# A change to a kernel

A Trainium2 kernel in Tile for eight cores. Each change is traced through the code before it is run; then its result is given, and at the end why.

## The inputs

From the reference program:

~~~python
D_MODEL = 1024
BATCH = 1
SEQ = 1024
DEPTH = 1
N_HEADS = 16
HEAD_DIM = 64
ATTN_WIDTH = N_HEADS * HEAD_DIM
KV_LATENT = 128
IDX_HEADS = 8
IDX_DIM = 64
TOPK_MAX = 256
Q_BLOCK = 128
RNN_WIDTH = 1024
RNN_BLOCKS = 16
RNN_BLOCK_DIM = RNN_WIDTH // RNN_BLOCKS
CONV_WIDTH = 4
LRU_C = 8.0
NORM_EPS = 1e-6
SPLITS = (ATTN_WIDTH, KV_LATENT, IDX_HEADS * IDX_DIM, IDX_DIM, IDX_HEADS, ATTN_WIDTH, RNN_WIDTH, RNN_WIDTH, 2 * D_MODEL)
IN_WIDTH = sum(SPLITS)
kernel_name = 'hybrid_dsa_rglru_gated_block'
_drawn_inputs = setup_float32
def setup_float32(seed: int = 0) -> dict:
    key = jax.random.key(0)
    ks = jax.random.split(key, 24)
    f32 = jnp.float32
    def nrm(k, shape, scale):
        return jax.random.normal(k, shape, f32) * scale
    u = jax.random.uniform(ks[20], (DEPTH, RNN_WIDTH), f32, minval=0.9, maxval=0.999)
    return {
        'x': jax.random.normal(ks[0], (BATCH, SEQ, D_MODEL), f32),
        'norm_gain': 1.0 + nrm(ks[1], (DEPTH, D_MODEL), 0.01),
        'w_in': nrm(ks[2], (DEPTH, D_MODEL, IN_WIDTH), D_MODEL ** -0.5),
        'b_merge': nrm(ks[3], (DEPTH, 2 * D_MODEL), 0.01),
        'kv_norm_gain': 1.0 + nrm(ks[4], (DEPTH, KV_LATENT), 0.01),
        'w_uk': nrm(ks[5], (DEPTH, N_HEADS, KV_LATENT, HEAD_DIM), KV_LATENT ** -0.5),
        'w_uv': nrm(ks[6], (DEPTH, N_HEADS, KV_LATENT, HEAD_DIM), KV_LATENT ** -0.5),
        'idx_ln_gain': 1.0 + nrm(ks[7], (DEPTH, IDX_DIM), 0.01),
        'idx_ln_bias': nrm(ks[8], (DEPTH, IDX_DIM), 0.01),
        'w_attn_proj': nrm(ks[9], (DEPTH, ATTN_WIDTH, D_MODEL), ATTN_WIDTH ** -0.5),
        'conv_w': nrm(ks[10], (DEPTH, CONV_WIDTH, RNN_WIDTH), CONV_WIDTH ** -0.5),
        'conv_b': nrm(ks[11], (DEPTH, RNN_WIDTH), 0.01),
        'w_rg_a': nrm(ks[12], (DEPTH, RNN_BLOCKS, RNN_BLOCK_DIM, RNN_BLOCK_DIM), RNN_BLOCK_DIM ** -0.5),
        'b_rg_a': nrm(ks[13], (DEPTH, RNN_WIDTH), 0.01),
        'w_rg_x': nrm(ks[14], (DEPTH, RNN_BLOCKS, RNN_BLOCK_DIM, RNN_BLOCK_DIM), RNN_BLOCK_DIM ** -0.5),
        'b_rg_x': nrm(ks[15], (DEPTH, RNN_WIDTH), 0.01),
        'lru_lambda': jnp.log(u) - jnp.log1p(-u),
        'w_rnn_proj': nrm(ks[16], (DEPTH, RNN_WIDTH, D_MODEL), RNN_WIDTH ** -0.5),
        'w_out': nrm(ks[17], (DEPTH, D_MODEL, D_MODEL), D_MODEL ** -0.5),
        'final_norm_gain': 1.0 + nrm(ks[18], (D_MODEL,), 0.01),
    }
def setup_float32(seed=0):
    import zlib
    import numpy as np
    out = dict(_drawn_inputs(seed))
    spreads = {}
    factors = {'norm_gain': 3.038,
     'b_merge': 25.393,
     'kv_norm_gain': 8.0,
     'idx_ln_gain': 4.535,
     'idx_ln_bias': 6.169,
     'conv_b': 8.0,
     'b_rg_a': 64.0,
     'b_rg_x': 64.0,
     'final_norm_gain': 33.701}
    for name, (base, spread) in spreads.items():
        noise = np.random.default_rng([zlib.crc32(name.encode()), seed]).standard_normal(out[name].shape)
        drawn = base * np.exp(spread * noise) if base else spread * noise
        out[name] = __import__('jax').numpy.asarray(drawn.astype(out[name].dtype))
    for name, factor in factors.items():
        out[name] = (out[name] * factor).astype(out[name].dtype)
    return out
def setup_inputs():
    return {k: jnp.asarray(v).astype(jnp.bfloat16) for k, v in setup_float32(0).items()}
~~~

## The kernel

This version passes the check below. Parts that the changes do not touch are left out, as marked.

~~~python
from statistics import NormalDist
import ml_dtypes
import numpy as np
import concourse.bass as bass
import concourse.tile as tile
from concourse import mybir
from concourse.libnrt import (
    TRN2_NUM_CORES_PER_NODE,
    PhysicalAddress,
    get_dma_mask_from_physical,
    logical_to_physical_core_id,
)
from concourse.kernels.custom_comms.mesh import (
    tile_mesh_allgather_device,
    tile_mesh_alltoall_device,
)
AF = mybir.ActivationFunctionType
ALU = mybir.AluOpType
AX = mybir.AxisListType
BF = mybir.dt.bfloat16
F32 = mybir.dt.float32
HF = mybir.dt.float16
WSC = 16.0
GROUPS = [list(range(8))]
ALL = ("core_a", "core_b", "hbm")
H = 16
NEG = -1.0e30
KMAX = 256
N_COUNT = 5
K = 4
TV = 29
CNEG = -1.0e15
OFF_Q, OFF_A, OFF_G, OFF_XR, OFF_GR, OFF_M = 0, 1024, 1736, 2760, 3784, 4808
NA = 712
def input_shard_spec():
    return {
        "conv_w": (None, None, ALL),
        "conv_b": (None, ALL),
        "w_rg_a": (None, ALL, None, None),
        "b_rg_a": (None, ALL),
        "w_rg_x": (None, ALL, None, None),
        "b_rg_x": (None, ALL),
        "lru_lambda": (None, ALL),
    }
# ... lines 45 to 64 left out
def kernel(tc, ins, outs):
# ... lines 66 to 73 left out
    with ExitStack() as es:
# ... lines 75 to 80 left out
        def psA(name):
            return ps.tile([128, 1024], F32, tag="A", bufs=2, name=name)
        def psB(name):
            return ps.tile([128, 512], F32, tag="B", bufs=4, name=name)
        def psT(name, dt=HF):
            return ps.tile([128, 8, 128], dt, tag="B", bufs=4, name=name)
        identf = const.tile([128, 128], F32, name="identf")
        nc.gpsimd.iota(identf[:], pattern=[[1, 128]], base=0, channel_multiplier=-1,
                       allow_small_or_imprecise_dtypes=True)
        rga = const.tile([128, 2, 128], BF, name="rga")
        nc.gpsimd.memset(rga[:], 0.0)
        wA = wp.tile([128, 8, NA], BF, tag="wA", name="wA")
        xo = const.tile([128, 1024], BF, name="xo")
        gB = const.tile([128, 1024], BF, tag="gB", name="gB")
        nc.scalar.dma_start(out=gB[:], in_=ins["norm_gain"][0].partition_broadcast(128))
        for b, q in enumerate((nc.sync, nc.scalar)):
            q.dma_start(out=xo[64 * b:64 * b + 64, :], in_=x[bass.ds(pid * 64 + 512 * b, 64), :])
        nc.scalar.preload_act_table_set("natural_log_exp_and_others")
        for d0, c0, c1 in ((0, 0, 128), (128, 640, 712)):
            nc.sync.dma_start(out=wA[:, :, d0:d0 + c1 - c0], in_=w_in[:, :, OFF_A + c0:OFF_A + c1])
        prow2 = const.tile([16, 128], BF, name="prow2")
        def brow(name, ap, n):
            t = const.tile([128, n], BF, name=name)
            nc.sync.dma_start(out=t[:], in_=ap.partition_broadcast(128))
            return t
# ... lines 106 to 109 left out
        bmr = const.tile([16, 128], BF, name="bmr")
        nc.sync.dma_start(out=bmr[:], in_=ins["b_merge"][0].rearrange("(k p) -> k p", p=128))
        tv = const.tile([128, TV], F32, name="tv")
# ... lines 113 to 117 left out
        wR = wp.tile([128, 2, 8, 128], BF, tag="wR", name="wR")
        srow = const.tile([2, 1152], BF, name="srow")
        hbm = const.tile([128, 16], F32, name="hbm")
        identb = const.tile([128, 128], BF, name="identb")
        id4 = const.tile([128, 128], BF, name="id4")
        ident = const.tile([128, 128], HF, name="ident")
        eps = const.tile([128, 2], F32, name="eps")
        nc.vector.memset(eps[:, 0:1], 1e-6)
        nc.vector.memset(eps[:, 1:2], 1e-30)
        junk = big.tile([128, 1024], HF, name="junk")
        def rsq(out, in_, n, scale=1.0):
            t = sm.tile([128, 16], F32, tag="powt", name="powt")
            nc.scalar.activation(out=t[:, :n], in_=in_, func=AF.Ln, scale=scale, bias=eps[:, 0:1])
            nc.scalar.activation(out=out, in_=t[:, :n], func=AF.Exp, scale=-0.5)
        def rms_rows(src, name):
            ss = sm.tile([128, 1], F32, tag="ss", name=name + "ss")
            nc.scalar.activation(out=junk[:], in_=src, func=AF.Square, accum_out=ss[:])
            rs = sm.tile([128, 1], F32, tag="rs", name=name + "rs")
            rsq(rs[:], ss[:], 1, 1.0 / 1024)
            return rs
        cols = const.tile([128, 16], F32, name="cols")
        W = {}
        def wload(name, src):
            t = wp.tile([128, 8, 1024], BF, tag="W", bufs=4, name=name)
            nc.sync.dma_start(out=t[:], in_=src)
            W[name] = t
        wuk = wp.tile([128, 16, 64], BF, name="wuk")
        wuv = wp.tile([128, 16, 64], BF, name="wuv")
        def LOADS():
# ... lines 147 to 159 left out
            R["fgB"] = const.tile([128, 1024], BF, tag="gB", name="fgB")
# ... lines 161 to 164 left out
        cbias = big.tile([128, 1024], F32, tag="f5", name="cbias")
        onesm = const.tile([128, 128], HF, name="onesm")
        io8 = const.tile([128, 8], F32, name="io8")
        lowm = const.tile([128, 1], F32, name="lowm")
        sgn = const.tile([128, 4], F32, name="sgn")
        thr = const.tile([128, 4], F32, name="thr")
        sel = const.tile([128, 2, 2, 64], BF, name="sel")
        def CBIAS():
            sio = big.tile([128, 1024], F32, tag="f1", name="sio")
            nc.gpsimd.iota(sio[:], pattern=[[1, 1024]], base=0, channel_multiplier=0,
                           allow_small_or_imprecise_dtypes=True)
            X["sio"] = sio
        def CBIAS2():
            sio = X["sio"]
            nc.vector.tensor_scalar(out=cbias[:], in0=sio[:], scalar1=tvec, scalar2=CNEG,
                                    op0=ALU.is_gt, op1=ALU.mult)
            nc.vector.scalar_tensor_tensor(out=cbias[:], in0=sio[:], scalar=-1e-9, in1=cbias[:],
                                           op0=ALU.mult, op1=ALU.add)
# ... lines 183 to 195 left out
        def AUGL():
            nc.gpsimd.tensor_scalar(out=id4[:], in0=identb[:], scalar1=4.0, scalar2=None, op0=ALU.mult)
        def IDENT():
            for t in (ident, identb, identf):
                nc.vector.tensor_scalar(out=t[:], in0=identf[:], scalar1=0.0, scalar2=None, op0=ALU.is_equal)
        def COLS2():
            ppt2 = ps.tile([128, 8], BF, tag="B", bufs=4, name="ppt2")
            nc.tensor.transpose(ppt2[:], prow2[0:8, :], identb[0:8, 0:8])
            nc.vector.tensor_copy(cols[:, 8:16], ppt2[:])
        ET = mybir.EngineType
        es.enter_context(tc.manual_schedule(engines={ET.PE, ET.DVE, ET.Activation, ET.Pool, ET.SP}))
        xoT = const.tile([128, 8, 128], HF, tag="xoT", name="xoT")
        xoTl = const.tile([128, 8, 128], HF, tag="xoTl", name="xoTl")
        X = {}
        R = {}
        def RMS():
            X["rs"] = rms_rows(xo[:], "o")
        def XN1():
            X["o"] = big.tile([128, 1024], F32, tag="f4", name="xn_o")
            nc.vector.tensor_tensor(out=X["o"][:], in0=xo[:], in1=gB[:], op=ALU.mult)
        def XN2():
            rs = X["rs"][:, 0:1]
            X["h"] = big.tile([128, 1024], HF, tag="b0", name="xn_h")
            X["l"] = big.tile([128, 1024], HF, tag="b1", name="xn_l")
            for b in range(2):
                sl = slice(512 * b, 512 * b + 512)
                nc.vector.tensor_scalar(out=X["h"][:, sl], in0=X["o"][:, sl], scalar1=rs, scalar2=None, op0=ALU.mult)
            for b in range(2):
                sl = slice(512 * b, 512 * b + 512)
                nc.vector.scalar_tensor_tensor(out=X["l"][:, sl], in0=X["o"][:, sl], scalar=rs, in1=X["h"][:, sl],
                                               op0=ALU.mult, op1=ALU.subtract)
        def OWT(n, b):
            t, src = ((xoT, X["h"]), (xoTl, X["l"]))[n]
            pt = ps.tile([128, 4, 128], HF, tag="B", bufs=4, name="pto")
            for k in range(4):
                nc.tensor.transpose(pt[:, k, :], src[:, (4 * b + k) * 128:(4 * b + k + 1) * 128], ident[:])
            (nc.vector.tensor_copy if n * b else nc.scalar.copy)(t[:, 4 * b:4 * b + 4, :], pt[:])
        xG = [big.tile([128, 8, 4, 128], HF, tag=f"X8{b}", name=f"xG{b}") for b in range(2)]
        kG = const.tile([128, 8, 256], HF, tag="kT0", name="kG")
        cG = const.tile([128, 8, 128], HF, name="cG")
        c_nat = const.tile([128, 8, 128], HF, name="c_nat")
        mine = const.tile([128, 2, 256], HF, name="mine")
        wi = const.tile([128, 8], F32, name="wi")
        rc = const.tile([128, 4], F32, name="rc")
        kmv = const.tile([128, 2], F32, name="kmv")
        k32 = const.tile([128, 64], F32, name="k32")
        kn = const.tile([128, 2, 2, 64], HF, name="kn")
        def keys(hf, n, o):
            return kG[o:o + 64, :, 128 * n + 64 * hf:128 * n + 64 * hf + 64]
        def KV():
            pz = X["pz"] = ps.tile([128, 512], F32, tag="A", bufs=2, name="pz")
            for n, t in enumerate((xoT, xoTl)):
                for k in range(8):
                    nc.tensor.matmul(pz[:, 0:200], t[:, k, :], wA[:, k, 0:200], start=n + k == 0, stop=n * k == 7)
        def KN():
            pz = X["pz"]
            bk = sm.tile([128, 6], F32, tag="bk", name="bk")
# ... lines 253 to 255 left out
            kt = const.tile([128, 64], F32, name="kt")
# ... lines 257 to 263 left out
        def KT():
            ptk = ps.tile([128, 2, 128], HF, tag="B", bufs=4, name="ptk")
            for n in range(2):
                nc.tensor.transpose(ptk[:, n, :], kn[:, n].rearrange("p a b -> p (a b)"), ident[:])
            nc.vector.tensor_copy(mine[:, 0], ptk[:].rearrange("p a b -> p (a b)"))
        def CN():
            pz = X["pz"]
            nc.scalar.activation(out=junk[:, 0:128], in_=pz[:, 0:128], func=AF.Square, accum_out=rc[:, 1:2])
            rsq(rc[:, 2:3], rc[:, 1:2], 1, 1.0 / 128)
            X["cn"] = sm.tile([128, 128], HF, tag="cn", name="cn")
            nc.vector.scalar_tensor_tensor(out=X["cn"][:], in0=pz[:, 0:128], scalar=rc[:, 2:3], in1=kvB[:],
                                           op0=ALU.mult, op1=ALU.mult)
            nc.vector.tensor_copy(wi[:], pz[:, 192:200])
        def CTR():
            ptc = ps.tile([128, 128], HF, tag="B", bufs=4, name="ptc")
            nc.tensor.transpose(ptc[:], X["cn"][:], ident[:])
            nc.scalar.copy(mine[:, 1, 0:128], ptc[:])
        def ends(n):
            return ((xG[0][:].rearrange("p r k t -> p r (k t)"), xoT[:, 0:4, :].rearrange("p k t -> p (k t)")),
                    (xG[1][:].rearrange("p r k t -> p r (k t)"), xoT[:, 4:8, :].rearrange("p k t -> p (k t)")),
                    (kG[:], mine[:, 0]), (cG[:], mine[:, 1, 0:128]))[n]
        def SEND(n):
            dst, src = ends(n)
            X["cc"].remote_dma_broadcast_einops(dst, src, remote_sem=X["cc"].sems[n], repeat="R p f -> S p R f")
        def RECV(n):
            X["cc"].wait_inc(X["cc"].sems[n], 16, acquire=[ends(n)[0]])
        cT = const.tile([128, 1024], HF, name="cT")
        def CTC():
            nc.gpsimd.tensor_copy(cT[:].rearrange("p (h r t) -> p h r t", h=2, r=8),
                                  cG[:, :, 0:128].rearrange("p r (h t) -> p h r t", h=2))
        def CNAT():
            pt = psT("ptn")
            for b in range(8):
                nc.tensor.transpose(pt[:, b, :], cT[:, 128 * b:128 * b + 128], ident[:])
            nc.scalar.copy(c_nat[:], pt[:])
        qih = const.tile([128, 4, 128], HF, name="qih")
        qil = const.tile([128, 4, 128], HF, name="qil")
        def QI(half):
            pq = X["pq", half] = psB(f"pqi{half}")
            for m in range(2):
                o = 128 * m
                for k in range(8):
                    st = wA[:, k, 200 + 256 * half + o:328 + 256 * half + o]
                    nc.tensor.matmul(pq[:, o:o + 128], st, xoT[:, k, :], start=k == 0, stop=False)
                    nc.tensor.matmul(pq[:, o:o + 128], st, xoTl[:, k, :], start=False, stop=k == 7)
        def QIE(half):
            src = X["pq", half][:, 0:256]
            hi = qih[:, 2 * half:2 * half + 2].rearrange("p a b -> p (a b)")
            nc.scalar.copy(hi, src)
            nc.vector.tensor_tensor(out=qil[:, 2 * half:2 * half + 2].rearrange("p a b -> p (a b)"), in0=src, in1=hi,
                                    op=ALU.subtract)
        sc = const.tile([128, 1024], F32, name="sc")
        def SC(hf, jp):
            sl = slice(512 * hf, 512 * hf + 512)
            pr = psA(f"pr{jp}{hf}")
            for q_, k_, first, last in ((qih, 0, True, False), (qih, 1, False, False), (qil, 0, False, True)):
                for u in range(2):
                    o = 64 * u
                    nc.tensor.matmul(pr[:, 512 * u:512 * u + 512], q_[o:o + 64, jp, :], keys(hf, k_, o),
                                     start=first, stop=last)
            for u in range(2):
                rl = wk.tile([128, 512], F32, tag="rl" if u else "rs", bufs=3 if u else 4, name=f"rl{2 * jp + u}{hf}")
                nc.scalar.activation(out=rl[:], in_=pr[:, 512 * u:512 * u + 512], func=AF.Relu)
                X["rl", hf, jp, u] = rl
        def ACC(hf, jp, u):
            sl = slice(512 * hf, 512 * hf + 512)
            j = 2 * jp + u
            nc.vector.scalar_tensor_tensor(out=sc[:, sl], in0=X["rl", hf, jp, u][:], scalar=wi[:, j:j + 1],
                                           in1=(sc if j else cbias)[:, sl], op0=ALU.mult, op1=ALU.add)
        ukT = const.tile([128, 8, 128], BF, name="ukT")
        qT = const.tile([128, 8, 128], HF, tag="xoTl", name="qT")
        ql = const.tile([128, 2, H, 64], HF, name="ql")
        def UKS():
            nc.gpsimd.tensor_tensor(out=wuk[:], in0=wuk[:], in1=tv[:, 13:29].unsqueeze(2).to_broadcast([128, 16, 64]),
                                    op=ALU.mult)
        def UK():
            pt = psT("pt_uk", BF)
            for m in range(8):
                nc.tensor.transpose(pt[:, m, :], wuk[:, 2 * m:2 * m + 2, :].rearrange("p a d -> p (a d)"), identb[:])
            nc.scalar.copy(ukT[:], pt[:])
        def QQ(g):
            pq = psB(f"pq{g}")
            for m in range(4):
                for k in range(8):
                    nc.tensor.matmul(pq[:, m * 128:(m + 1) * 128],
                                     W["q"][:, k, (4 * g + m) * 128:(4 * g + m + 1) * 128], xoT[:, k, :],
                                     start=k == 0, stop=k == 7)
            nc.scalar.mul(qT[:, 4 * g:4 * g + 4, :].rearrange("p a b -> p (a b)"), pq[:], tv[:, 12:13])
        def QL(g):
            pq = psA(f"pl{g}")
            for m in range(8):
                h = 8 * g + m
                o = 64 * (h % 2)
                c0 = (m % 2) * 512 + (m // 2) * 128
                nc.tensor.matmul(pq[:, c0:c0 + 128], ukT[o:o + 64, h // 2, :], qT[o:o + 64, h // 2, :],
                                 start=True, stop=True)
            for half in range(2):
                nc.scalar.mul(ql[:, half, 8 * g:8 * g + 8, :].rearrange("p (a b) t -> p b a t", b=2),
                              pq[:].rearrange("p (b a t) -> p b a t", b=2, a=4)[:, :, :, 64 * half:64 * half + 64], 0.125)
        nsp = const.tile([128, 2], F32, name="nsp")
        hb = const.tile([128, 2], F32, name="hb")
        def RP():
            ab = sm.tile([128, 1], F32, tag="ab", name="ab")
            nc.scalar.activation(out=ab[:], in_=cols[:, 15:16], func=AF.Abs)
            nc.scalar.activation(out=ab[:], in_=ab[:], func=AF.Exp, scale=-1.0)
            nc.scalar.activation(out=ab[:], in_=ab[:], func=AF.Ln, bias=1.0)
            rl_ = sm.tile([128, 1], F32, tag="rl_", name="rl_")
            nc.gpsimd.tensor_scalar(out=rl_[:], in0=cols[:, 15:16], scalar1=-1.0, scalar2=0.0, op0=ALU.mult, op1=ALU.max)
            nc.gpsimd.tensor_tensor(out=ab[:], in0=ab[:], in1=rl_[:], op=ALU.add)
            nc.gpsimd.tensor_scalar(out=nsp[:, 0:1], in0=ab[:], scalar1=-4.0, scalar2=None, op0=ALU.mult)
            nc.gpsimd.tensor_scalar(out=nsp[:, 1:2], in0=ab[:], scalar1=4.0, scalar2=None, op0=ALU.mult)
            nc.gpsimd.tensor_scalar(out=hb[:], in0=cols[:, 13:15], scalar1=0.5, scalar2=None, op0=ALU.mult)
        def big32(tag, name):
            return big.tile([128, 1024], F32, tag=tag, name=name)
        late = wp.tile([128, 8 * NA], HF, tag="wA", name="late")
        olT = late[:, 0:2048].rearrange("p (a b) -> p a b", a=H)
        xc = late[:, 2048:3072]
        sg = late[:, 3072:4096]
        og = late[:, 4096:5120]
        dcw = late[:, 5120:5632].rearrange("p (a b) -> p a b", a=4)
        def DCW():
            nc.gpsimd.tensor_tensor(out=dcw, in0=ident[:].unsqueeze(1).to_broadcast([128, 4, 128]),
                                    in1=cols[:, 8:12].unsqueeze(2).to_broadcast([128, 4, 128]), op=ALU.mult)
        prx, first = {}, {}
        def PRX(n, q):
            hf, k0 = q // 4, 2 * (q % 4)
            if (n, hf) not in prx:
                prx[n, hf] = psB(f"prx{n}{hf}")
                first[n, hf] = k0
            for k in range(k0, k0 + 2):
                nc.tensor.matmul(prx[n, hf][:], wR[:, n, k, :], xG[k // 4][:, :, k % 4, 64 * hf:64 * hf + 64],
                                 start=k == first[n, hf], stop=q == 3 + 4 * hf and k == k0 + 1)
        def PRXE(n, hf):
            if hf == 0 and n == 0:
                R["xr"] = big.tile([128, 1028], HF, tag="p1", name="xr")
                nc.gpsimd.memset(R["xr"][:, 0:4], 0.0)
            elif hf == 0:
                R["gr"] = big32("p2", "gr")
            dst = R["gr"][:, 512 * hf:512 * hf + 512] if n else R["xr"][:, 4 + 512 * hf:516 + 512 * hf]
            nc.scalar.copy(dst, prx[n, hf][:])
        def CONV():
            pc = psA("pconv")
            for hf in range(2):
                for n in range(4):
                    nc.tensor.matmul(pc[:, hf * 512:(hf + 1) * 512], dcw[:, n, :],
                                     R["xr"][:, hf * 512 + n + 1:hf * 512 + n + 513], start=n == 0, stop=n == 3)
            nc.scalar.activation(out=xc, in_=pc[:], func=AF.Identity, bias=cols[:, 12:13])
        def RG():
            R["tr"], R["ti"] = big32("f0", "tr"), big32("f1", "ti")
            for n, dst in enumerate((R["tr"], R["ti"])):
                for hf in range(2):
                    sl = slice(hf * 512, (hf + 1) * 512)
                    pg = psB(f"prg{n}{hf}")
                    nc.tensor.matmul(pg[:], rga[:, n, :], xc[:, sl], start=True, stop=True)
                    nc.scalar.activation(out=dst[:, sl], in_=pg[:], func=AF.Tanh, scale=0.5, bias=hb[:, n:n + 1])
        def REC1():
            tr, ti = R["tr"], R["ti"]
            xi = R["xi"] = big32("p3", "xi")
            nc.gpsimd.tensor_tensor(out=xi[:], in0=ti[:], in1=xc, op=ALU.mult)
            nc.gpsimd.tensor_tensor(out=xi[:], in0=xi[:], in1=xc, op=ALU.add)
            av = R["av"] = big32("f2", "av")
            nc.scalar.activation(out=av[:], in_=tr[:], func=AF.Exp, scale=nsp[:, 0:1], bias=nsp[:, 0:1])
            tl = R["tl"] = wp.tile([128, 1024], F32, tag="wR", name="tl")
            nc.scalar.activation(out=tl[:], in_=tr[:], func=AF.Tanh, scale=nsp[:, 1:2], bias=nsp[:, 1:2])
        def REC1B():
            tr, tl, av = R["tr"], R["tl"], R["av"]
            nc.gpsimd.tensor_tensor(out=tr[:], in0=av[:], in1=av[:], op=ALU.mult)
            nc.gpsimd.tensor_tensor(out=tr[:], in0=tr[:], in1=tl[:], op=ALU.mult)
            nc.gpsimd.tensor_tensor(out=tl[:], in0=tr[:], in1=tl[:], op=ALU.add)
        def TG():
            gr, tg = R["gr"], const.tile([128, 1024], F32, name="tg")
            R["tg"] = tg
            nc.scalar.activation(out=tg[:], in_=gr[:], func=AF.Tanh, scale=0.5)
            nc.gpsimd.tensor_tensor(out=tg[:], in0=tg[:], in1=gr[:], op=ALU.mult)
            nc.gpsimd.tensor_tensor(out=tg[:], in0=tg[:], in1=gr[:], op=ALU.add)
        def LNT():
            nc.scalar.preload_act_table_set("natural_log_exp_and_others")
        def TNT():
            nc.scalar.preload_act_table_set("exp_and_others")
        def REC2():
            tl, xi = R["tl"], R["xi"]
            nc.scalar.activation(out=tl[:], in_=tl[:], func=AF.Ln, bias=eps[:, 1:2])
        def REC3():
            tl, xi = R["tl"], R["xi"]
            nc.scalar.activation(out=tl[:], in_=tl[:], func=AF.Exp, scale=0.5)
            nc.gpsimd.tensor_tensor(out=xi[:], in0=xi[:], in1=tl[:], op=ALU.mult)
        def SCAN():
            hs = R["ti"]
            nc.vector.tensor_tensor_scan(out=hs[:], data0=R["av"][:], data1=R["xi"][:], initial=0.0,
                                         op0=ALU.mult, op1=ALU.add)
            hg = big.tile([128, 8, 2, 64], HF, tag="p1", name="hg")
            for hf, eng in enumerate((nc.vector, nc.gpsimd)):
                eng.tensor_tensor(
                    out=hg[:, :, hf, :], in0=hs[:, hf * 512:(hf + 1) * 512].rearrange("p (a b) -> p a b", a=8),
                    in1=R["tg"][:, hf * 512:(hf + 1) * 512].rearrange("p (a b) -> p a b", a=8), op=ALU.mult)
            hgo = R["hgo"] = const.tile([128, 8, 128], HF, tag="kT0", name="hgo")
            tile_mesh_alltoall_device(tc, hgo[:], hg[:].rearrange("p a b c -> p a (b c)"), replica_groups=GROUPS)
        gm = wp.tile([128, 2048], HF, tag="wRs", name="gm")
        def BM():
            ptb = ps.tile([128, 16], BF, tag="B", bufs=4, name="ptb")
            nc.tensor.transpose(ptb[:], bmr[:], identb[0:16, 0:16])
            nc.scalar.mul(hbm[:], ptb[:], 0.5)
        def GM(hf, ms=range(4)):
            if 0 in ms:
                R["gm", hf] = psB(f"pm{hf}")
            pg = R["gm", hf]
            wm = W["m0"] if hf < 2 else W["m1"]
            for m in ms:
                o = (hf % 2) * 512 + m * 128
                for k in range(8):
                    nc.tensor.matmul(pg[:, m * 128:m * 128 + 128], wm[:, k, o:o + 128], xoT[:, k, :],
                                     start=k == 0, stop=k == 7)
        def GMT(hf):
            for m in range(4):
                o = hf * 512 + m * 128
                nc.scalar.activation(out=gm[:, o:o + 128], in_=R["gm", hf][:, m * 128:m * 128 + 128], func=AF.Tanh,
                                     scale=0.5, bias=hbm[:, 4 * hf + m:4 * hf + m + 1])
        def GA(hf):
            pg = R["ga", hf] = psB(f"pg{hf}")
            for k in range(8):
                nc.tensor.matmul(pg[:], xoT[:, k, :], W["g"][:, k, hf * 512:(hf + 1) * 512], start=k == 0, stop=k == 7)
            if hf == 0:
                R["th"] = big.tile([128, 2, 512], F32, tag="b2", name="thg")
            nc.scalar.activation(out=R["th"][:, hf], in_=pg[:], func=AF.Tanh, scale=0.5)
        def GAE(hf):
            nc.vector.scalar_tensor_tensor(out=sg[:, hf * 512:(hf + 1) * 512], in0=R["th"][:, hf], scalar=1.0,
                                           in1=R["ga", hf][:], op0=ALU.add, op1=ALU.mult)
        S = const.tile([128, 4], F32, name="S")
        M = const.tile([128, 2], F32, name="M")
        slp = const.tile([128, 1], F32, name="slp")
        def GUESS1():
            bst = const.tile([128, 6], F32, name="bst")
            mv = R["mv"] = const.tile([128, 2], F32, name="mv")
            sd = R["sd"] = const.tile([128, 1], F32, name="sd")
            nc.vector.bn_stats(out=bst[:], in_=sc[:, 0:256])
            nc.vector.bn_aggr(out=mv[:], in_=bst[:])
            nc.vector.tensor_scalar(out=sd[:], in0=mv[:, 1:2], scalar1=1e18, scalar2=None, op0=ALU.min)
        def GUESS2():
            sd = R["sd"]
            nc.scalar.activation(out=sd[:], in_=sd[:], func=AF.Ln, bias=eps[:, 1:2])
            nc.scalar.activation(out=sd[:], in_=sd[:], func=AF.Exp, scale=0.5)
        def GUESS3():
            mv, sd = R["mv"], R["sd"]
            nc.vector.scalar_tensor_tensor(out=M[:, 0:1], in0=tv[:, 1:2], scalar=sd[:, 0:1], in1=mv[:, 0:1],
                                           op0=ALU.mult, op1=ALU.add)
            nc.gpsimd.tensor_tensor(out=slp[:], in0=sd[:], in1=tv[:, 2:3], op=ALU.mult)
            nc.gpsimd.tensor_scalar(out=sd[:], in0=sd[:], scalar1=6.0, scalar2=None, op0=ALU.mult)
            nc.gpsimd.tensor_tensor(out=S[:, 0:1], in0=mv[:, 0:1], in1=sd[:], op=ALU.subtract)
            nc.gpsimd.tensor_tensor(out=S[:, 2:3], in0=mv[:, 0:1], in1=sd[:], op=ALU.add)
            nc.gpsimd.tensor_scalar(out=S[:, 1:2], in0=tvec, scalar1=1.0, scalar2=KMAX + 1.0, op0=ALU.add, op1=ALU.max)
            nc.gpsimd.memset(S[:, 3:4], 0.0)
        V, A = nc.vector.tensor_copy, nc.scalar.copy
        IDENT()
        warm = psA("warm")
        for _ in range(13):
            nc.tensor.matmul(warm[:, 0:512], ident[:], ident[:].unsqueeze(1).to_broadcast([128, 4, 128]), start=True, stop=True)
        XN1()
        CONSTS()
        CBIAS()
        RMS()
        XN2()
        X["cs"] = ExitStack()
        X["cc"] = X["cs"].enter_context(tc.collective(
            replica_groups=GROUPS, shared_outs=[ends(n)[0] for n in range(4)], sems=4))
        for n in range(4):
            OWT(n // 2, n % 2)
            if n == 1:
                SEND(0)
        KV()
        KN()
        QI(0)
        KT()
        SEND(2)
        SEND(1)
        CN()
        QIE(0)
        CBIAS2()
        QI(1)
        CTR()
        SEND(3)
        LOADS()
        QIE(1)
        for n in range(4):
            RECV(n)
        X["cs"].close()
        CTC()
        SC(0, 0)
        ACC(0, 0, 0)
        SC(0, 1)
        ACC(0, 0, 1)
        SC(1, 0)
        COLS2()
        DCW()
        UKS()
        for jp in range(1, 4):
            for u in range(2):
                ACC(0, jp, u)
                ACC(1, jp - 1, u)
            if jp < 3:
                SC(0, jp + 1)
                SC(1, jp)
            if jp == 2:
                PRX(0, 1)
                SC(1, 3)
        GUESS1()
        CNAT()
        GUESS2()
        ACC(1, 3, 0)
        ACC(1, 3, 1)
        GUESS3()
        for q in (0, 2, 3, 4, 5, 6, 7):
            PRX(0, q)
# ... lines 576 to 578 left out
        RP()
        nc.scalar.preload_act_table_set("exp_and_others")
        junkf = big.tile([128, 1024], F32, tag="f4", name="junkf")
        for it in range(N_COUNT):
            nc.vector.tensor_scalar(out=junkf[:], in0=sc[:], scalar1=M[:, 0:1], scalar2=None, op0=ALU.is_ge,
                                    op1=ALU.add, accum_out=M[:, 1:2])
            mk = sm.tile([128, 4], mybir.dt.uint32, tag="mk", name=f"mk{it}")
# ... lines 586 to 591 left out
            if it == 0:
                dm = sm.tile([128, 1], F32, tag="dm", name="dm")
# ... lines 594 to 596 left out
            else:
                D = sm.tile([128, 2], F32, tag="D", name=f"D{it}")
                q_ = sm.tile([128, 1], F32, tag="q_", name=f"q_{it}")
# ... lines 600 to 605 left out
        few = const.tile([128, 1], mybir.dt.uint32, name="few")
        nc.vector.tensor_copy(few[:], tv[:, 3:4])
        zero = const.tile([128, 1], F32, name="zero")
        nc.vector.memset(zero[:], 0.0)
        E = const.tile([128, 2], F32, name="E")
        nc.vector.tensor_scalar(out=E[:, 0:1], in0=S[:, 1:2], scalar1=-float(KMAX), scalar2=None, op0=ALU.add)
        nc.vector.tensor_scalar(out=E[:, 1:2], in0=S[:, 3:4], scalar1=-1.0, scalar2=KMAX - 1.0, op0=ALU.mult, op1=ALU.add)
        isl = const.tile([128, 1], mybir.dt.uint32, name="isl")
        nc.vector.tensor_tensor(out=isl[:], in0=E[:, 0:1], in1=E[:, 1:2], op=ALU.is_le)
        sg_ = const.tile([128, 1], F32, name="sg_")
# ... lines 616 to 619 left out
        dv = big.tile([128, 1024], F32, tag="f5", name="dv")
# ... lines 621 to 623 left out
        v8 = const.tile([128, 8], F32, name="v8")
        nc.vector.max(v8[:], dv[:])
        oh = const.tile([128, 8], F32, name="oh")
        nc.vector.tensor_scalar(out=E[:, 1:2], in0=E[:, 1:2], scalar1=7.0, scalar2=None, op0=ALU.min)
        nc.vector.scalar_tensor_tensor(out=oh[:], in0=io8[:], scalar=E[:, 1:2], in1=v8[:], op0=ALU.is_equal, op1=ALU.mult)
        tau = const.tile([128, 1], F32, name="tau")
# ... lines 630 to 632 left out
        mk01 = big.tile([128, 1024], BF, tag="b0", name="mk01")
# ... lines 634 to 642 left out
        TG()
        CONV()
        QQ(0)
        RG()
        BM()
        QQ(1)
        QL(0)
        QL(1)
        REC1()
        sums = const.tile([128, 4, 2, 2], F32, name="sums")
        nmax = const.tile([128, 4, 2, 2], F32, name="nmax")
        rsum = const.tile([128, 4, 4], F32, name="rsum")
        pT2 = [big.tile([128, 12, 2, 128], HF, tag=f"X8{b}", name=f"pT{b}") for b in range(2)]
        ogT = const.tile([128, 8, 128], HF, tag="xoTl", name="ogT")
        nlm = [0]
        def products(pl, hf, h, col, half):
            nc.tensor.matmul(pl[:, hf * 512:hf * 512 + 512], ql[:, half, h:h + 2, :].rearrange("p a b -> p (a b)"),
                             cT[:, col:col + 512], start=True, stop=True)
        def softmax_part(pl, lo_, n, mask, g, half, u, lm, p):
            j = 2 * g + u
            nc.vector.tensor_tensor_reduce(out=lm[:, lo_:lo_ + n], in0=pl[:, lo_:lo_ + n], in1=mask, scale=tv[:, 4 + j:5 + j],
                                           scalar=3.0e38, op0=ALU.add, op1=ALU.min,
                                           accum_out=nmax[:, g, half, u:u + 1])
            nc.scalar.activation(out=p[:, lo_:lo_ + n], in_=lm[:, lo_:lo_ + n], func=AF.Exp, scale=-1.0,
                                 bias=nmax[:, g, half, u:u + 1], accum_out=sums[:, g, half, u:u + 1])
        def new_lm(name):
            nlm[0] += 1
            return (big.tile([128, 1024], F32, tag=f"f{4 + nlm[0] % 2}", name="lm" + name),
                    wk.tile([128, 1024], HF, tag="rl", bufs=3, name="p" + name))
        live = {}
        def LG(n):
            g, c = divmod(n, 3)
            pl = psA(f"lg{n}")
            if c == 0:
                args = [(u, 4 * g + 2 * u, 0, 0) for u in range(2)]
            else:
                args = [(hf, 4 * g + 2 * (c - 1), 512 * hf, 1) for hf in range(2)]
            for hf, h, col, half in args:
                products(pl, hf, h, col, half)
            live["pl", n] = pl
        def SM(n):
            g, c = divmod(n, 3)
            pl = live.pop(("pl", n))
            lm, p = new_lm(f"{n}")
            if c == 0:
                for u in range(2):
                    softmax_part(pl, 512 * u, 512, mA[:], g, 0, u, lm, p)
            else:
                softmax_part(pl, 0, 1024, mB[:], g, 1, c - 1, lm, p)
            live["p", n] = p
        def TR(n):
            p = live.pop(("p", n))
            pt = psT(f"ptp{n}")
            for b in range(8):
                nc.tensor.transpose(pt[:, b, :], p[:, b * 128:(b + 1) * 128], ident[:])
            live["pt", n] = pt
        def EV(n):
            g, c = divmod(n, 3)
            pT = pT2[g % 2]
            pt = live.pop(("pt", n))
            if c == 0:
                dst, src = pT[:, 0:4], pt[:].rearrange("p (u b) t -> p b u t", u=2)
            else:
                dst, src = pT[:, 4:12, c - 1], pt[:]
            (nc.scalar.copy if c == 1 else nc.vector.tensor_copy)(dst, src)
        def PV(g):
            pT = pT2[g % 2]
            po = psB(f"po{g}")
            for b in range(4):
                nc.tensor.matmul(po[:, 0:256], c_nat[:, b, :], pT[:, b].rearrange("p a b -> p (a b)"),
                                 start=b == 0, stop=b == 3)
            for b in range(8):
                nc.tensor.matmul(po[:, 256:512], c_nat[:, b, :], pT[:, 4 + b].rearrange("p a b -> p (a b)"),
                                 start=b == 0, stop=b == 7)
            live["po", g] = po
        def PVE(g):
            po = live.pop(("po", g))
            nc.scalar.copy(olT[:, 4 * g:4 * g + 4, :].rearrange("p h (a t) -> p a h t", a=2),
                           po[:].rearrange("p (a h t) -> p a h t", a=2, h=4))
        def SUMS(g):
            pr = ps.tile([128, 2, 2], F32, tag="B", bufs=4, name=f"prs{g}")
            for half in range(2):
                for h2 in range(2):
                    nc.tensor.matmul(pr[64 * half:64 * half + 64, :, h2], identf[:, 64 * h2:64 * h2 + 64],
                                     sums[:, g, half, :], start=True, stop=True)
            live["pr", g] = pr
        def SUMSE(g):
            nc.vector.reciprocal(rsum[:, g], live.pop(("pr", g))[:].rearrange("p a b -> p (a b)"))
            sgr = sm.tile([128, 4, 64], F32, tag="k32", name=f"sgr{g}")
            nc.gpsimd.tensor_tensor(out=sgr[:], in0=sg[:, 256 * g:256 * g + 256].rearrange("p (h d) -> p h d", h=4),
                                    in1=rsum[:, g].unsqueeze(2).to_broadcast([128, 4, 64]), op=ALU.mult)
            live["sgr", g] = sgr
        def UV(g):
            pov = ps.tile([128, 256], F32, tag="B", bufs=4, name=f"pov{g}")
            for m in range(4):
                nc.tensor.matmul(pov[:, m * 64:m * 64 + 64], olT[:, 4 * g + m, :], wuv[:, 4 * g + m, :],
                                 start=True, stop=True)
            live["pov", g] = pov
        def UVE(g):
            nc.vector.tensor_tensor(out=og[:, 256 * g:256 * g + 256], in0=live.pop(("pov", g))[:],
                                    in1=live.pop(("sgr", g))[:].rearrange("p h d -> p (h d)"), op=ALU.mult)
        def OT(g):
            pt = ps.tile([128, 2, 128], HF, tag="B", bufs=4, name=f"pto{g}")
            for m in range(2):
                nc.tensor.transpose(pt[:, m, :], og[:, 256 * g + 128 * m:256 * g + 128 * m + 128], ident[:])
            live["pto", g] = pt
        def OTE(g):
            nc.vector.tensor_copy(ogT[:, 2 * g:2 * g + 2, :], live.pop(("pto", g))[:])
        yr = big.tile([128, 1024], F32, tag="f1", name="yr")
        def rnn_proj(hf):
            py = psB(f"pyr{hf}")
            for m in range(4):
                o = 512 * hf + 128 * m
                for k in range(8):
                    nc.tensor.matmul(py[:, 128 * m:128 * m + 128], W["rp"][:, k, o:o + 128], R["hgo"][:, k, :],
                                     start=k == 0, stop=k == 7)
            live["pyr", hf] = py
        def rnn_gate(hf):
            sl = slice(512 * hf, 512 * hf + 512)
            py = live.pop(("pyr", hf))
            nc.vector.scalar_tensor_tensor(out=yr[:, sl], in0=gm[:, 1024 + 512 * hf:1536 + 512 * hf], scalar=1.0,
                                           in1=py[:], op0=ALU.add, op1=ALU.mult)
        pya = []
        def attn_proj(ks):
            if not pya:
                pya.extend(psA(f"pya{hf}") for hf in range(2))
            for hf in range(2):
                for m in range(4):
                    o = 512 * hf + 128 * m
                    for k in ks:
                        nc.tensor.matmul(pya[hf][:, 128 * m:128 * m + 128], W["ap"][:, k, o:o + 128], ogT[:, k, :],
                                         start=m + k == 0, stop=m == 3 and k == 7)
        lo2, hi2 = range(2), range(2, 4)
        fill = {0: [(GMT, 0), (GMT, 1)], 1: [(GA, 0)], 2: [(GAE, 0), (GA, 1)], 3: [(GAE, 1), (LNT,)], 4: [(REC2,)],
                5: [(REC3,)], 6: [(GM, 2, lo2)], 7: [(SCAN,), (GM, 2, hi2)], 8: [(TNT,), (GMT, 2)], 9: [(GM, 3, lo2)],
                10: [(GM, 3, hi2)], 11: [(GMT, 3)], 12: [(rnn_proj, 0)], 13: [(rnn_gate, 0), (attn_proj, range(0, 2))]}
        for n in (12, 14, 15, 17):
            fill.setdefault(n, [])
        for g in range(4):
            for d, f in ((4, SUMS), (5, SUMSE), (5, PV), (6, PVE), (7, UV), (8, UVE), (9, OT), (10, OTE)):
                d += g < 2 and d > 6
                if not (g == 2 and d > 8):
                    fill.setdefault(3 * g + d, []).append((f, g))
        for n, f, *a in ((14, OT, 2), (14, attn_proj, range(2, 4)), (15, OTE, 2), (17, attn_proj, range(4, 6))):
            fill[n].append((f, *a))
        pf = []
        def residual():
            for hf in range(2):
                pf.append(psB(f"pf{hf}"))
                nc.tensor.matmul(pf[hf][:], id4[:], xo[:, hf * 512:(hf + 1) * 512], start=True, stop=False)
        GM(0)
        LG(0)
        LG(1)
        mA = big.tile([128, 512], F32, tag="b1", name="mA")
        mB = big.tile([128, 1024], F32, tag="p0", name="mB")
        pms = [psB(f"pmask{n}") for n in range(3)]
        for n in range(3):
            o = 512 * (n // 2)
            nc.tensor.matmul(pms[n][:], srow[:, 1024:1152], srow[:, o:o + 512], start=True, stop=False)
        for n, (dst, half, sl) in enumerate(((mA[:], 0, slice(0, 512)), (mB[:, 0:512], 1, slice(0, 512)),
                                             (mB[:, 512:1024], 1, slice(512, 1024)))):
            nc.tensor.matmul(pms[n][:], sel[:, half].rearrange("p a b -> p (a b)"), mk01[:, sl], start=False, stop=True)
            (nc.scalar.copy if n else nc.vector.tensor_copy)(dst, pms[n][:])
        REC1B()
        GM(1)
        for n in range(20):
            if 2 <= n + 1 < 12:
                LG(n + 1)
            if n < 12:
                SM(n)
            if 1 <= n <= 12:
                TR(n - 1)
            if 2 <= n <= 13:
                EV(n - 2)
            for f, *a in fill.get(n, ()):
                f(*a)
        every_ = wp.tile([128, 4, 8, 256], BF, tag="W", bufs=4, name="every")
        every = [every_[:, c] for c in range(4)]
        nc.gpsimd.memset(every_[:], 0.0)
        cc = es.enter_context(tc.collective(replica_groups=GROUPS, shared_outs=[every_[:]], sems=4))
        nc.scalar.preload_act_table_set("natural_log_exp_and_others")
        ssf = const.tile([128, 3], F32, name="ssf")
        attn_proj(range(6, 8))
        ya = big.tile([128, 1024], F32, tag="f2", name="ya")
        mxT = big.tile([128, 8, 128], HF, tag="b1", name="mxT")
        residual()
        rnn_proj(1)
        for c in range(5):
            if c == 2:
                rnn_gate(1)
            if c < 4:
                sl = slice(256 * c, 256 * c + 256)
                nc.vector.scalar_tensor_tensor(out=ya[:, sl], in0=gm[:, sl], scalar=1.0, in1=pya[c // 2][:, 256 * (c % 2):256 * (c % 2) + 256],
                                               op0=ALU.add, op1=ALU.mult)
                nc.vector.scalar_tensor_tensor(out=mxT[:, 2 * c:2 * c + 2, :].rearrange("p k t -> p (k t)"), in0=yr[:, sl],
                                               scalar=0.5, in1=ya[:, sl], op0=ALU.mult, op1=ALU.add)
            if c:
                for hf in range(2):
                    for k in range(2 * c - 2, 2 * c):
                        nc.tensor.matmul(pf[hf][:], mxT[:, k, :],
                                         W["wo"][:, k, hf * 512:(hf + 1) * 512], start=False, stop=k == 7)
        nc.scalar.activation(out=junk[:, 0:512], in_=pf[0][:], func=AF.Square, accum_out=ssf[:, 0:1])
        nc.vector.tensor_scalar(out=ssf[:, 2:3], in0=ssf[:, 0:1], scalar1=1.0 / 1024, scalar2=16e-6, op0=ALU.mult, op1=ALU.add)
        nc.scalar.activation(out=junk[:, 512:1024], in_=pf[1][:], func=AF.Square, accum_out=ssf[:, 1:2])
        rf = const.tile([128, 1], F32, name="rf")
        nc.scalar.activation(out=ssf[:, 1:2], in_=ssf[:, 1:2], func=AF.Ln, scale=1.0 / 1024, bias=ssf[:, 2:3])
        nc.scalar.activation(out=rf[:], in_=ssf[:, 1:2], func=AF.Exp, scale=-0.5)
        yo = big.tile([128, 4, 256], BF, tag="b0", name="yo")
        for c in range(4):
            nc.vector.scalar_tensor_tensor(out=yo[:, c], in0=pf[c // 2][:, 256 * (c % 2):256 * (c % 2) + 256], scalar=rf[:, 0:1],
                                           in1=R["fgB"][:, 256 * c:256 * c + 256], op0=ALU.mult, op1=ALU.mult)
        ov = outs[0][0].rearrange("(h r p) n -> h p r n", h=2, r=8)
        for half in range(2):
            nc.sync.dma_start(out=ov[half][:, 0, :], in_=yo[64 * half:64 * half + 64].rearrange("p c n -> p (c n)"))
        if True:
            for arm in tc.SwitchCoreId([ET.Pool], n=TRN2_NUM_CORES_PER_NODE):
                r = arm.logical % 8
                phys = logical_to_physical_core_id(arm.logical - r)
                to = PhysicalAddress.from_phys(phys)
                for c in range(4 if r else 0):
                    cc.remote_dma(every[c][:, r, :], yo[:, c], remote_sem=cc.sems[c], pid=to.pnc, routing_id=to.rid,
                                  dma_engine_mask=get_dma_mask_from_physical(arm.pa.phys, phys))
                if r == 0:
                    base = arm.logical
                    inc = sum(get_dma_mask_from_physical(logical_to_physical_core_id(base + n), phys).bit_count()
                              for n in range(1, 8))
                    cc.wait_entry_barrier(synchronizes=[every_[:]])
                    for c in range(4):
                        cc.wait_inc(cc.sems[c], inc, acquire=[every[c]])
        for c in range(4):
            for half in range(2):
                nc.sync.dma_start(out=ov[half][:, 1:8, 256 * c:256 * c + 256], in_=every[c][64 * half:64 * half + 64, 1:8])
~~~

## The check

Each version is built for the chip and then run in the instruction-level simulator with its race detector on. The run must end, and the outputs must be finite and agree with the reference within bounds. A version can fail by a data race, a semaphore race, a deadlock, NaN or inf, wrong values, a read of memory that it has not written, or a refusal by the build. The simulator fills memory that was never written with NaN and refuses most reads of bytes that still belong to an earlier tile. Tile gives a tile its slot at its first write; tiles of one tag take their slots in the order in which the code first writes them, while other ready work may be reordered; a deadlock over slots is found when the kernel is built. The race detector takes semaphore waits and drains, with what follows from them, as order. Queue order serves between TensorE's matmuls and transposes, except in the row-tile case below; on another engine it does not order a compute instruction's write after an earlier compute instruction's read, whatever the distance. It also counts as data races, when nothing orders them, two engines on one PSUM bank and 32-partition quadrant, reads included; two matmuls from different row tiles of one tiling mode into one bank and quadrant; and two Pool instructions in which different Q7 cores both read or both write the same 16 partitions, the cores being counted from each operand's start partition. A wait on an engine's compute instruction covers its earlier compute instructions. Most reads of SBUF or PSUM bytes last written under another tensor's name are refused, padding included.

## Change 1, to the kernel above

~~~diff
--- before.py
+++ after.py
@@ -773,9 +773,10 @@
                         nc.tensor.matmul(pya[hf][:, 128 * m:128 * m + 128], W["ap"][:, k, o:o + 128], ogT[:, k, :],
                                          start=m + k == 0, stop=m == 3 and k == 7)
         lo2, hi2 = range(2), range(2, 4)
-        fill = {0: [(GMT, 0), (GMT, 1)], 1: [(GA, 0)], 2: [(GAE, 0), (GA, 1)], 3: [(GAE, 1), (LNT,)], 4: [(REC2,)],
-                5: [(REC3,)], 6: [(GM, 2, lo2)], 7: [(SCAN,), (GM, 2, hi2)], 8: [(TNT,), (GMT, 2)], 9: [(GM, 3, lo2)],
-                10: [(GM, 3, hi2)], 11: [(GMT, 3)], 12: [(rnn_proj, 0)], 13: [(rnn_gate, 0), (attn_proj, range(0, 2))]}
+        fill = {0: [(GMT, 0), (GMT, 1)], 1: [(GA, 0)], 2: [(GAE, 0), (GA, 1)], 3: [(GAE, 1), (LNT,)],
+                4: [(REC2,), (GM, 2, lo2)], 5: [(REC3,)], 7: [(SCAN,), (GM, 2, hi2)], 8: [(TNT,), (GMT, 2), (GM, 3, lo2)],
+                9: [(GM, 3, hi2)], 11: [(GMT, 3)], 12: [(rnn_proj, 0)], 13: [(rnn_gate, 0), (attn_proj, range(0, 2))]}
+        on_pe = (GM, GA, SUMS, PV, UV, OT, rnn_proj, attn_proj)
         for n in (12, 14, 15, 17):
             fill.setdefault(n, [])
         for g in range(4):
@@ -810,12 +811,16 @@
                 LG(n + 1)
             if n < 12:
                 SM(n)
+            for f, *a in fill.get(n, ()):
+                if f in on_pe:
+                    f(*a)
             if 1 <= n <= 12:
                 TR(n - 1)
             if 2 <= n <= 13:
                 EV(n - 2)
             for f, *a in fill.get(n, ()):
-                f(*a)
+                if f not in on_pe:
+                    f(*a)
         every_ = wp.tile([128, 4, 8, 256], BF, tag="W", bufs=4, name="every")
         every = [every_[:, c] for c in range(4)]
         nc.gpsimd.memset(every_[:], 0.0)
~~~

### Trace

1. The diff, hunk by hunk.
   - The `fill` literal: `(GM, 2, lo2)` moves from trip 6 to 4, `(GM, 3, lo2)` from 9 to 8, `(GM, 3, hi2)` from 10 to 9. This touches PSUM tiles `pm2`, `pm3` of tag "B" (4 slots).
   - New tuple `on_pe` names GM, GA, SUMS, PV, UV, OT, rnn_proj, attn_proj.
   - The loop: fills in `on_pe` now run before `TR(n-1)` and `EV(n-2)`; all others run after them. This touches the order of every tag "B" tile and of the reads of `ql`, `pT2`, `olT`, `og`, `ogT`, `sums`.

2. The moved GM calls. `GM(2, lo2)` creates `pm2` through `if 0 in ms` at trip 4, and `hi2` fills columns 256 to 511 at trip 7. `GMT(2)` is at trip 8, after both. `GM(3, lo2)` is at 8, `hi2` at 9, `GMT(3)` at 11. `R["gm", 2]` and `R["gm", 3]` exist before each use. Keys 6 and 10 vanish from the literal, but the `setdefault` calls and `fill.get` cover them. The operands `W["m1"]` and `xoT` do not change. This part closes.

3. Tag "B" slots, early trips. Question: does a PE instruction wait for a slot that only a later PE instruction can free?
   - Trip 2: `pg0`, `ptp0` live, then `pg1`, `ptp1`: four.
   - Trip 4: `ptp2` live, then `pm2`, `prs0`, `ptp3`: four.
   - Trip 5: `ptp3`, `pm2`, `prs0` live, `po0` makes four, and `ptp4` is a fifth. It gets a slot from `EV(3)` or `SUMSE(0)`, both on VectorE and dependent only on PE work already issued (`LG(5)` precedes `SM(5)`).
   No cycle is found here.

4. Trip 8, the fullest. Live: `pm2`, `prs1`, `ptp6`. PE asks for `pm3`, `pov0`, `po1`, `ptp7` in that order. The first takes the free slot; the next three take those freed by `EV(6)`, `SUMSE(1)` and `GMT(2)`. `EV(6)` needs `TR(6)` from trip 7, `SUMSE(1)` needs `SUMS(1)` from trip 7, and `GMT(2)` needs the `hi2` half from trip 7. `SM(8)` in front of them needs `LG(8)` from trip 7, and its `p` slot (three of tag "rl") needs `TR(5)`. None needs trip 8's stalled PE work, so this closes. Trip 11 works alike: `po2`, `pov1`, `ptp10` follow releases by `EV(9)`, `OTE(0)`, `SUMSE(2)`, `GMT(3)`.

5. Data order within a trip. The split changes the pair order whenever a PE fill consumes what a non-PE fill of the same trip writes. For general g the distances are SUMS 4, SUMSE and PV 5, PVE 6, UV 7, UVE 8, OT 9, OTE 10, with one added to the last four for g < 2. Each producer here is a trip earlier than its consumer.
   - `PV(g)` at 3g+5 needs `EV(3g+2)`, which runs at 3g+4.
   - `SUMS(g)` at 3g+4 needs `SM(3g+2)` at 3g+2.
   - `UV(g)` follows `PVE(g)` by one or two trips.
   - `rnn_proj(0)` at 12 needs `hgo` from `SCAN` at 7.
   - `attn_proj(range(0, 2))` at 13 needs `OTE(0)` at 11.
   These close.

6. The exceptions are in the line `for n, f, *a in ((14, OT, 2), (14, attn_proj, range(2, 4)), (15, OTE, 2), (17, attn_proj, range(4, 6)))`. The list of trip 14 is, by hand:
   - g = 1: `OTE` at 3 + 10 + 1 = 14.
   - g = 2: `UVE` at 6 + 8 = 14; OT and OTE are skipped because d > 8.
   - g = 3: `SUMSE` and `PV` at 9 + 5 = 14.
   - then `OT(2)` and `attn_proj(range(2, 4))`.
   Before, the order was OTE(1), UVE(2), SUMSE(3), PV(3), OT(2), attn_proj. Now it is PV(3), OT(2), attn_proj, then OTE(1), UVE(2), SUMSE(3).

7. What does `OT(2)` read? `nc.tensor.transpose(pt[:, m, :], og[:, 256 * g + 128 * m:...], ident[:])` with g = 2 reads `og` columns 512 to 767. Their only writer is `UVE(2)`: `nc.vector.tensor_tensor(out=og[:, 256 * g:256 * g + 256], ...)`, which is now traced after the read. Tile derives dependencies from the order of the code, so the read has no producer to wait for, and `UVE(2)` becomes a write that waits for it.

8. Which bytes are those? `og = late[:, 4096:5120]`, so the columns are 4608 to 4863 of `late`, bytes 9216 to 9727 per partition. `late` has tag "wA", as does `wA` (8 × 712 × 2 = 11392 bytes). The printed writers of `late` are olT, xc, sg, dcw (ending at column 5631 but starting at 5120) and `og` of groups 0 and 1. None covers 4608 to 4863. The bytes were never written under `late`; at best they hold data of `wA`. The read is therefore of memory not written under that name, on every schedule.

9. The second exception: `attn_proj(range(2, 4))` reads `ogT[:, 2:4, :]`, which `OTE(1)` writes (`ogT[:, 2 * g:2 * g + 2, :]`, g = 1), also now traced later. `ogT` shares tag "xoTl" with `xoTl` and `qT`, so its chunks 2 and 3 hold another tile's data. This is the same kind of fault, after `OT(2)` on the PE queue.

10. Does the new order deadlock instead, which the build would report first? `OTE(1)` now waits for `attn_proj(range(2, 4))`, which follows `OT(2)` on PE, and `OT(2)` needs a slot for `pto2`. Held at trip 14: `pto1`, `prs3`, `pov2`; the slot of `pyr0` is freed by `rnn_gate(0)` at trip 13 and taken by `po3`. The readers of `pto1`, `pov2` and `prs3` are `OTE(1)`, `UVE(2)`, `SUMSE(3)`, all at or behind the blocked VectorE head. The reader of `po3` is `PVE(3)`, an `nc.scalar.copy` at trip 15 on ScalarE. It needs only `PV(3)`, which is in front of `OT(2)`, and no ScalarE work between it and trip 12 waits on VectorE. So `po3` is released, `pto2` gets its slot, and the queues go on. No cycle.

11. Remaining places. `OT(3)` at 18 follows `UVE(3)` at 17; `attn_proj(range(4, 6))` at 17 follows `OTE(2)` at 15; `attn_proj(range(6, 8))` is after the loop and after `OTE(3)` at 19. These stay right.

12. Weighing. The slot pressure closes on every trip walked, narrowly at 14. The read by `OT(2)` of `og` columns 512 to 767 precedes their only write on every schedule, and `attn_proj(range(2, 4))` repeats the fault on `ogT`. The build has no printed ground to refuse, since both tiles hold slots from earlier partial writes. The forecast is a refused read of bytes not written by `late`; a deadlock at trip 14 is the nearest alternative.

Verdict before the run: it reads memory that it has not written, or goes out of bounds (chance of passing: 3 in 100).

### Result

The version read memory that it had not written, or went out of bounds.

~~~text
concourse.bass_interp.WorkerFailure: Worker process crashed during simulation: 1 (exit code 1), 2 (exit code 1), 3 (exit code 1), 4 (exit code 1), 5 (exit code 1), 6 (exit code 1), 7 (exit code 1), 8 (exit code 1)
Worker 1 raised RuntimeError: Attempt to read data for sbuf tensor ogT_818 (id: 139) accessed memory that's potentially conflicting with
- qT_189 (line 334, id: 53)
(The other workers' errors are in this exception's `raised`, and on stderr.)
~~~

## Trying a fix

Step 9 found it: `ogT_818` (id 139) is read by `attn_proj(range(2, 4))` before `OTE(1)`, over bytes of `qT_189` (line 334, id 53), both tag "xoTl". The twin read by `OT(2)` in step 7 needs the same cure: both belong in trip 15.

~~~diff
--- before.py
+++ after.py
@@ -785,5 +785,5 @@
                 if not (g == 2 and d > 8):
                     fill.setdefault(3 * g + d, []).append((f, g))
-        for n, f, *a in ((14, OT, 2), (14, attn_proj, range(2, 4)), (15, OTE, 2), (17, attn_proj, range(4, 6))):
+        for n, f, *a in ((15, OT, 2), (15, attn_proj, range(2, 4)), (15, OTE, 2), (17, attn_proj, range(4, 6))):
             fill[n].append((f, *a))
         pf = []
~~~

At trip 15 both reads follow `UVE(2)` and `OTE(1)` of trip 14, and `OTE(2)` still follows `OT(2)`, since it runs in the second pass. Tag "B" gets easier: `pto1`, `pov2` and `prs3` all have their readers traced before `pto2` is asked for, with only `po3` beside it. `attn_proj(range(4, 6))` stays at 17. The remaining risk is a fault of the reordered earlier trips that the refused read hid. Chance of passing: 88 in 100.

The patched version passed the check.

The patch cures the fault: the version passed, though it was not run on a chip, and both reads now follow their writers by a trip. It adds no order beyond those dependencies. It gives up only the early place of `OT(2)` and `attn_proj(range(2, 4))` in trip 14; the split and the moved GM calls stay. The run tested both moves together, so neither is proven alone. Taking both functions out of `on_pe` is another place to mend.

## Why change 1 failed

The rule comes from the code and the message: Tile orders accesses as traced, and the simulator refuses most reads of another tile's bytes. Before the change, one pass ran trip 14 in list order, so the regular entries `OTE(1)` and `UVE(2)` came in front of the appended readers.

A chip would be harmed too: by the code, `qT` values would enter the projection, and `OTE(1)` would write too late.

The trace in hindsight. The forecast was right. Step 6 decided it, with its recount of trip 14, and step 9 named the exact pair, `ogT` over `xoTl` or `qT`.

Step 12 ranked the other read first: "a refused read of bytes not written by `late`". The printed error is the one of step 9. The read in step 8 precedes its write in the printed code and stands earlier on the PE queue. Why the shown worker did not report it is not settled; the other workers' errors are not printed. The patched version lacks this second fault, because `OT(2)` in trip 15 again follows `UVE(2)`.

The failing version reached simulation, so the build found no deadlock, and the slot doubts of steps 3, 4 and 10 are settled. One detail of step 1 is wrong without effect on the forecast: it lists `ql` among the reads whose order the split touches, but only `LG` reads `ql`, and `LG` stays in front of both passes.

To carry over. When a loop's work list is split into two passes by engine, list for each trip every pair in which an entry moved forward now passes an entry left behind, both touch the same bytes, and at least one of them writes. Here the moved entries read what the entries left behind write. Include entries appended outside the regular distances, such as `attn_proj` at trip 14.
